# Two adaptive layers mixing attention, S5 and retention, then routed experts

A Trainium2 kernel in Tile, and a series of changes to it. Each change is traced through the code, then its result is given.

Each layer first mixes 256 tokens by attention, an S5 state-space scan and retention, then routes them to 32 experts that run as rounds of two or four. In `mixing`, steps are registered with `at(g, ...)` under a group number and `run(g)` traces them between the matmuls of the large products. `manual_schedule` holds PE to the order of the code, and in the routing part of `moe` VectorE too; elsewhere VectorE, and throughout ScalarE and the DMA queues, are ordered by Tile through data dependencies and tile slots. Work tiles share tags such as "b2", "y2" and "b1" with a fixed number of slots, and PSUM tiles come from `ps(tag)` with two banks a tag. In `experts`, tokens are gathered per block into `hg`, each round runs `slots`, `gate_up`, `turned` and `down`, and `scatter` takes the results held in `ys` back to token order.

## The inputs

The reference program's inputs, by name, type and shape:

~~~text
x: float32 [1, 256, 1024]
c: float32 [1, 1024]
norm1_g: float32 [2, 1024]
norm2_g: float32 [2, 1024]
w_ada: float32 [2, 1024, 6144]
b_ada: float32 [2, 6144]
w_in: float32 [2, 1024, 2816]
attn_rel_bias: float32 [2, 8, 192]
ssm_a_re: float32 [2, 16, 64]
ssm_a_im: float32 [2, 16, 64]
ssm_log_dt: float32 [2, 16]
ssm_b_re: float32 [2, 16, 64, 16]
ssm_b_im: float32 [2, 16, 64, 16]
ssm_c_re: float32 [2, 16, 16, 64]
ssm_c_im: float32 [2, 16, 16, 64]
ssm_d: float32 [2, 256]
ssm_w_glu: float32 [2, 256, 256]
ssm_b_glu: float32 [2, 256]
ret_gn_g: float32 [2, 256]
w_out: float32 [2, 1024, 1024]
moe_w_group: float32 [2, 1024, 4]
moe_b_group: float32 [2, 4]
moe_w_expert: float32 [2, 1024, 32]
moe_b_expert: float32 [2, 32]
moe_w_gate: float32 [2, 32, 1024, 256]
moe_w_up: float32 [2, 32, 1024, 256]
moe_w_down: float32 [2, 32, 256, 1024]
final_g: float32 [1024]
~~~

## The kernel

This version passes the check below. Parts that the changes do not touch are left out, as marked.

~~~python
import collections
import contextlib
import numpy as np
import concourse.bacc as bacc
import concourse.bass as bass
import concourse.tile as tile
from concourse import mybir
from concourse.bass_utils import run_bass_kernel_spmd
F32 = mybir.dt.float32
F32R = mybir.dt.float32r
BF16 = mybir.dt.bfloat16
I32 = mybir.dt.int32
AF = mybir.ActivationFunctionType
ALU = mybir.AluOpType
AX = mybir.AxisListType
L = 2
S = 256
D = 1024
NE = 32
CAP = 64
FIX, HEAVY, LIGHT = 6, 6, 32
DYN = NE - FIX
ORDER = ["fixed"] * 3 + ["light", "heavy"] * 3 + ["light"] * 2
EPS = 1e-6
PRIO = 200
NW = 7
# ... lines 27 to 34 left out
PAR, NPAR = _cols([("bglu", 2), ("dskip", 2), ("gng", 2), ("bre", 256), ("bim", 256), ("cre", 256), ("cim", 256),
                   ("wglu", 512)])
PRB, NPRB = _cols([("rb", 40), ("wr", 320)])
CST, NCST = _cols([("c", 8), ("g1n", 16), ("g2n", 16), ("bada", 96), ("are", 16), ("aim", 16), ("ldt", 16),
                   ("ident", 128), ("tri", 128), ("iota", 64), ("d8", 8), ("cos", 64), ("sin", 64),
                   ("decay", 16), ("fg", 8)])
def body(tc, I, O):
    nc = tc.nc
    V, G, A, PE, SP = nc.vector, nc.gpsimd, nc.scalar, nc.tensor, nc.sync
    with tc.tile_pool(name="cp", bufs=1) as cp, tc.tile_pool(name="ring", bufs=NW) as ring, \
            tc.tile_pool(name="pp", bufs=2, space=bass.MemoryType.PSUM) as pp:
        cnt = [0]
        def nm(s):
            cnt[0] += 1
            return f"{s}_{cnt[0]}"
        BUFS = {"mix": {"early": 3, "b2": 13, "bT": 2, "r4": 2, "big": 2, "b4": 4, "y2": 8, "b1": 6, "wh": 5,
# ... lines 51 to 53 left out
        FIRST = {"mix": {"early", "par", "b2", "bT", "uT", "r4"}, "moe": {"ring2"}, "prep": set()}
        now = []
        @contextlib.contextmanager
        def phase(name):
            with tc.tile_pool(name=nm(name), bufs=1, reuse_waits="tile") as a, \
                    tc.tile_pool(name=nm(name), bufs=1, reuse_waits="tile") as b:
                now[:] = name, a, b
                yield
        def sb(shape, tag, dt=F32):
            name, a, b = now
            return (a if tag in FIRST[name] else b).tile(shape, dt, name=nm(tag), tag=tag, bufs=BUFS[name].get(tag, 1))
        def tagged(tag):
            return lambda shape, dt=F32: sb(shape, tag, dt)
        b4, b2, y2, b1_ = (tagged(t) for t in ("b4", "b2", "y2", "b1"))
        def big(dt=F32):
            return sb([128, 2048], "big", dt)
        def early(dt=F32):
            return sb([128, 2048], "early", dt)
        def ps(tag):
            return pp.tile([128, 512], F32, name=nm(tag), tag=tag, bufs=2)
        def wload(src, t=None):
            if t is None:
                t = ring.tile([128, 2048], F32, name=nm("w"), tag="w")
            SP.dma_start(t, src)
            return t
        def load_ada(l, g, k, t=None):
            return wload(I["w_ada"][l, k * 128:(k + 1) * 128, g * 2048:(g + 1) * 2048], t)
        ahead = {}
        def load_win(l, i):
            return ahead.pop((l, i), None) or wload(I["win"][l, i])
        def load_wout(l, j):
            t = ring.tile([128, 2048], F32, name=nm("w"), tag="w")
# ... lines 86 to 89 left out
        def wslot():
# ... lines 91 to 94 left out
            if i < NW2 + NW:
                return ring.tile([128, 2048], F32, name=nm("w"), tag="w")
            return sb([128, 2048], "ring3")
        def load_gu(l, e, h):
            t = wslot()
            src = I["wgu"][l, e, h] if isinstance(e, int) else I["wgu"][l, bass.ds(e, 1), h].rearrange("o p n -> (o p) n")
            SP.dma_start(t, src)
            return t.rearrange("p (k n) -> p k n", k=4)
        def load_wd(l, e):
            t = wslot().rearrange("p (f n) -> p f n", f=2)
            src = I["moe_w_down"][l, e] if isinstance(e, int) else \
                I["moe_w_down"][l, bass.ds(e, 1)].rearrange("o r n -> (o r) n")
            SP.dma_start(t, src.rearrange("(f p) n -> p f n", p=128))
            return t.rearrange("p f (h n) -> p f h n", h=2)
# ... lines 109 to 113 left out
        def part_wd(l, e, f, h):
            t = y2([128, 512])
            A.dma_start(t, I["moe_w_down"][l, e, f * 128:(f + 1) * 128, h * 512:(h + 1) * 512])
            return t
        cst = cp.tile([128, NCST], F32, name="cst")
        A.dma_start(cst, I["cst"])
        ada0 = [load_ada(0, 0, k) for k in range(8)]
        x = cp.tile([128, 2, 1024], F32, name="x")
        A.dma_start(x, I["x"].rearrange("o (t p) d -> p (o t) d", p=128))
        par, prb = {}, {}
        def load_par(l, eng):
            par[l] = sb([128, NPAR], "par")
            eng.dma_start(par[l], I["par"][l])
        def load_prb(l, eng):
            prb[l] = cp.tile([128, NPRB], F32, name=f"prb{l}", tag="prb")
            eng.dma_start(prb[l], I["prb"][l])
        load_prb(0, A)
        def C(n):
            return cst[:, CST[n][0]:CST[n][1]]
        def Pm(l, n):
            if n in PRB:
                return prb[l][:, PRB[n][0]:PRB[n][1]]
            if n in PAR:
                return par[l][:, PAR[n][0]:PAR[n][1]]
            w = (CST[n][1] - CST[n][0]) // L
            return cst[:, CST[n][0] + l * w:CST[n][0] + (l + 1) * w]
        ident = C("ident")
        mhalf = cp.tile([128, 4], F32, name="mhalf")
        G.memset(mhalf, -0.5)
        ones_bf = cp.tile([128, 128], BF16, name="ones_bf")
        G.memset(ones_bf, 1.0)
        tri_bf = cp.tile([128, 128], BF16, name="tri_bf")
        V.tensor_copy(tri_bf, C("tri"))
        th = cp.tile([128, 8], F32, name="cth")
        A.activation(th, C("c"), AF.Tanh, scale=0.5)
        c1 = cp.tile([128, 8], F32, name="cc1")
        V.scalar_tensor_tensor(c1, th, 1.0, C("c"), op0=ALU.add, op1=ALU.mult)
        V.tensor_scalar(c1, c1, 0.5, None, op0=ALU.mult)
        modT = [cp.tile([128, 48], F32, name=f"modT{l}") for l in range(L)]
        def ada_mm(acc, k, w):
            for t in range(4):
                PE.matmul(acc[32 * t:32 * t + 32, :], c1[:, k:k + 1].to_broadcast([128, 32]), w[:, t * 512:(t + 1) * 512],
                          start=(k == 0), stop=(k == 7), tile_position=(0, 32 * t))
# ... lines 157 to 173 left out
        def ada_row(acc):
            row = y2([128, 512])
            A.activation(row, acc, AF.Copy)
            return row
        gates, bias_row = {}, {}
        def ada_gate(l, g, acc):
            row = y2([128, 512])
            V.tensor_tensor(row, acc, bias_row.pop((l, g)), op=ALU.add)
            gr = gates[l, g] = b4([128, 1024]) if g == 1 else cp.tile([128, 1024], F32, name=nm("gr2"), tag="gr2")
# ... lines 183 to 186 left out
        def ada_biased(l, g, row):
            tp = ps("tr")
            for f in range(4):
                PE.transpose(tp[:, f * 128:(f + 1) * 128], row[:, f * 128:(f + 1) * 128], ident)
            V.tensor_copy(modT[l][:, g * 16:(g + 1) * 16].rearrange("p (t f) -> p t f", t=4),
                          tp.rearrange("p (f t r) -> p t f r", f=4, t=4)[:, :, :, 0])
# ... lines 193 to 199 left out
        def mod(l, i):
            return modT[l][:, i * 8:(i + 1) * 8]
# ... lines 202 to 215 left out
        def row_squares(ss, h, t, scr):
            A.activation(scr, x[:, t, h * 512:(h + 1) * 512], AF.Square, accum_out=ss[:, t, h:h + 1])
# ... lines 218 to 235 left out
        def round_(dst, src, scale):
            MAGIC = 12582912.0
            V.tensor_scalar(dst, src, scale, MAGIC, op0=ALU.mult, op1=ALU.add)
            V.tensor_scalar(dst, dst, -MAGIC, None, op0=ALU.add)
        LN2H, LN2L = 0.693359375, -2.12194440e-4
        COEF = [1.0 / 5040, 1.0 / 720, 1.0 / 120, 1.0 / 24, 1.0 / 6, 0.5, 1.0]
# ... lines 242 to 267 left out
        TWO_PI = 6.283185307179586
# ... lines 269 to 271 left out
        PI = 3.1415925
        def mod2pi(dst, src, n):
# ... lines 274 to 277 left out
            V.tensor_scalar(dst, dst, PI, -PI, op0=ALU.min, op1=ALU.max)
        def sincos(sn, cs, ang, half, neg=False):
            A.activation(sn, ang, AF.Sin, scale=(-1.0 if neg else 1.0))
            A.activation(half, ang, AF.Sin, scale=0.5)
            V.tensor_tensor(half, half, half, op=ALU.mult)
            V.tensor_scalar(cs, half, -2.0, 1.0, op0=ALU.mult, op1=ALU.add)
        fine_c = cp.tile([128, 16, 16], F32, name="fine_c")
        fine_s = cp.tile([128, 16, 16], F32, name="fine_s")
        crs_c = cp.tile([128, 16, 16], F32, name="crs_c")
        crs_s = cp.tile([128, 16, 16], F32, name="crs_s")
        radius = cp.tile([128, 16], F32, name="radius")
        co_re = cp.tile([128, 16], F32, name="co_re")
        co_im = cp.tile([128, 16], F32, name="co_im")
# ... lines 291 to 368 left out
        def s5(l, prep, uT, yT):
            E_, z_, end = {}, {}, {}
            def tables(st):
                q = l * 8 + st
                E = E_[st] = b2([128, 2, 256])
# ... lines 374 to 387 left out
            def inner(st0):
                bus = [ps("sc").rearrange("p (h s) -> p h s", h=2) for _ in range(2)]
                for c in range(2):
                    for i, bu in enumerate(bus):
                        o, h = 32 * ((st0 + i) % 4), st0 // 4
                        PE.matmul(bu[:, c], prep[0][c][o:o + 32, h, :], uT[o:o + 32, h, :], start=True, stop=True,
                                  tile_position=(o, 0))
                for i, bu in enumerate(bus):
                    scan(st0 + i, bu)
            def scan(st, bu):
                q = l * 8 + st
                E = E_.pop(st)
                m1 = b2([128, 2, 256])
                m2 = b2([128, 2, 256])
                V.tensor_tensor(m1, bu, E[:, 0, None, :].to_broadcast([128, 2, 256]), op=ALU.mult)
                V.tensor_tensor(m2, bu, E[:, 1, None, :].to_broadcast([128, 2, 256]), op=ALU.mult)
                V.tensor_tensor(m1[:, 0], m1[:, 0], m2[:, 1], op=ALU.subtract)
                V.tensor_tensor(m1[:, 1], m1[:, 1], m2[:, 0], op=ALU.add)
                w = m2
                r = radius[:, q:q + 1].to_broadcast([128, 256])
                for c in range(2):
                    V.tensor_tensor_scan(w[:, c], r, m1[:, c], 0.0, ALU.mult, ALU.add)
                z1 = b2([128, 2, 256])
                z2 = m1
                V.tensor_tensor(z1, w, E[:, 0, None, :].to_broadcast([128, 2, 256]), op=ALU.mult)
                V.tensor_tensor(z2, w, E[:, 1, None, :].to_broadcast([128, 2, 256]), op=ALU.mult)
                z_[st] = z1, z2
            def outer(h):
                if h == 0:
                    end["y"] = ps("ac").rearrange("p (h s) -> p h s", h=2)
                for i in range(4):
                    for j in range(4):
                        st = 4 * h + j
                        z1, z2 = z_[st]
                        w = (Pm(l, "cre"), Pm(l, "cre"), prep[1], Pm(l, "cim"))[i][:, st * 32:st * 32 + 32]
                        z = (z1[:, 0], z2[:, 1], z1[:, 1], z2[:, 0])[i]
                        PE.matmul(end["y"][32 * j:32 * j + 32, h, :], w, z, start=(i == 0), stop=(i == 3),
                                  tile_position=(0, 32 * j))
                for j in range(4):
                    del z_[4 * h + j]
            def finish():
                v = b2([128, 2, 256])
                for h in range(2):
                    V.scalar_tensor_tensor(v[:, h], uT[:, h], Pm(l, "dskip")[:, h:h + 1], end["y"][:, h],
                                           op0=ALU.mult, op1=ALU.add)
                t = b2([128, 2, 256])
                V.tensor_tensor(t, v, v, op=ALU.mult)
                V.tensor_scalar(t, t, 0.044715, 1.0, op0=ALU.mult, op1=ALU.add)
                V.tensor_tensor(t, t, v, op=ALU.mult)
                A.activation(t, t, AF.Tanh, scale=0.7978845608028654)
                V.tensor_scalar(v, v, 0.25, None, op0=ALU.mult)
                tf = t.rearrange("p h s -> p (h s)")
                vf = v.rearrange("p h s -> p (h s)")
                V.scalar_tensor_tensor(vf, tf, 1.0, vf, op0=ALU.add, op1=ALU.mult)
                end["v"] = v, t, tf, vf
            def glu():
                v, t, tf, vf = end["v"]
                zp = ps("sc").rearrange("p (h s) -> p h s", h=2)
                wg = Pm(l, "wglu").rearrange("p (k n) -> p k n", k=2)
                for f in range(2):
                    for k in range(2):
                        PE.matmul(zp[:, f], wg[:, k, f * 128:(f + 1) * 128], v[:, k], start=(k == 0), stop=(k == 1))
                for f in range(2):
                    A.activation(t[:, f], zp[:, f], AF.Tanh, bias=prep[2][:, f:f + 1])
                V.scalar_tensor_tensor(tf, tf, 1.0, vf, op0=ALU.add, op1=ALU.mult)
                A.activation(yT[0][:, 4:6, :], t, AF.Copy)
                G.tensor_tensor(yT[1][:, 4:6, :], t, yT[0][:, 4:6, :].bitcast(F32), op=ALU.subtract)
            return tables, inner, outer, finish, glu
        def attention(l, qT, kT, v, bias, yT):
            s_, p_ = {}, {}
            def scores(hp):
                scs = [ps("sc") for _ in range(2)]
                for a, b, q0, k1 in ((0, 256, 128, 256), (256, 384, 0, 128)):
                    for j, sc in enumerate(scs):
                        o = slice(64 * j, 64 * j + 64)
                        PE.matmul(sc[:, a:b], qT[o, hp, q0:q0 + 128], kT[o, hp, 0:k1], start=True, stop=True,
                                  tile_position=(64 * j, 0))
                for j, sc in enumerate(scs):
                    softmax(2 * hp + j, sc)
            def softmax(h, sc):
                s = s_[h] = y2([128, 512])
                mx = sb([128, 2], "mx")
# ... lines 470 to 487 left out
            def mix(hp):
                op = ps("ac")
                pT = [p_.pop(2 * hp + j) for j in range(2)]
                for t in range(2):
                    for j in range(2):
                        o, hc = 64 * j, slice((2 * hp + j) * 64, (2 * hp + j) * 64 + 64)
                        q, k = ((slice(0, 256), slice(0, 256)), (slice(128, 256), slice(256, 384)))[t]
                        PE.matmul(op[o:o + 64, q], v[:, t, hc], pT[j][:, k], start=(t == 0), stop=(t == 1),
                                  tile_position=(0, o), skip_group_check=True)
                A.activation(yT[0][:, hp, :], op[:, 0:256], AF.Copy)
                V.tensor_tensor(yT[1][:, hp, :], op[:, 0:256], yT[0][:, hp, :].bitcast(F32), op=ALU.subtract)
            return scores, turn, mix
        def retention(prep, qkr, vgr, yT):
            cos = C("cos").rearrange("p (t f) -> p t f", t=2)
            sin = C("sin").rearrange("p (t f) -> p t f", t=2)
            T_ = {}
            def start():
                T_["q"], T_["k"] = (y2([128, 2, 256]) for _ in range(2))
                T_["s"] = [y2([128, 512])[:, 0:384] for _ in range(4)]
            def rope(t):
                a = T_["a", t] = y2([128, 16, 32])
                b = y2([128, 8, 2, 32])
# ... lines 510 to 518 left out
            def turn(t):
                af = T_.pop(("a", t)).rearrange("p h f -> p (h f)")
                tp = ps("tr")
                for c in range(4):
                    PE.transpose(tp[:, c * 128:(c + 1) * 128], af[:, c * 128:(c + 1) * 128], ident)
                tk = slice(t * 128, (t + 1) * 128)
                for i, n in enumerate("qk"):
                    A.activation(T_[n][:, :, tk], tp[:, i * 256:(i + 1) * 256].rearrange("p (c s) -> p c s", c=2), AF.Copy)
            def scores(c):
                scs = [ps("sc") for _ in range(2)]
                kTr, qTr = T_["k"], T_["q"]
                for a, b, k0, q0 in ((0, 256, 0, 0), (256, 384, 128, 128)):
                    for j, sc in enumerate(scs):
                        o = slice(64 * j, 64 * j + 64)
                        PE.matmul(sc[:, a:b], kTr[o, c, k0:k0 + 128], qTr[o, c, q0:256], start=True, stop=True,
                                  tile_position=(64 * j, 0))
                for j, sc in enumerate(scs):
                    s = T_["s"][2 * c + j]
                    d = [C("decay")[:, t * 8 + 4 + 2 * c + j:][:, 0:1] for t in range(2)]
                    for t in range(2):
                        q = slice(256 * t, 256 * t + 128)
                        V.scalar_tensor_tensor(s[:, q], sc[:, q], d[t], C("tri"), op0=ALU.mult, op1=ALU.mult)
                    A.activation(s[:, 128:256], sc[:, 128:256], AF.Copy, scale=d[0])
            def mix(t):
                sT = T_["s"]
                yp = ps("tr")
                for h in range(4):
                    ye, vc = yp[:, h * 64:(h + 1) * 64], slice(h * 64, (h + 1) * 64)
                    PE.matmul(ye, sT[h][:, t * 128:(t + 1) * 128], vgr[:, 0, vc], start=True, stop=(t == 0))
                    if t:
                        PE.matmul(ye, sT[h][:, 256:384], vgr[:, 1, vc], start=False, stop=True)
                y = b1_([128, 4, 64])
                V.tensor_tensor(y, yp[:, 0:256].rearrange("p (h e) -> p h e", h=4),
                                C("decay")[:, t * 8:t * 8 + 4].unsqueeze(2).to_broadcast([128, 4, 64]), op=ALU.mult)
                mu = sb([128, 4], "rmu")
                V.tensor_reduce(mu, y, axis=AX.X, op=ALU.add)
                V.tensor_scalar(mu, mu, 1.0 / 64, None, op0=ALU.mult)
                V.tensor_tensor(y, y, mu.unsqueeze(2).to_broadcast([128, 4, 64]), op=ALU.subtract)
                sq = b1_([128, 4, 64])
                V.tensor_tensor(sq, y, y, op=ALU.mult)
                var = sb([128, 4], "rvar")
                V.tensor_reduce(var, sq, axis=AX.X, op=ALU.add)
                V.tensor_scalar(var, var, 1.0 / 64, EPS, op0=ALU.mult, op1=ALU.add)
                r = rsqrt(var, 4, "rv")
                V.tensor_tensor(y, y, r.unsqueeze(2).to_broadcast([128, 4, 64]), op=ALU.mult)
                tg = T_["g", t] = b1_([128, 256])
                gr = vgr[:, t, 256:512]
                A.activation(tg, gr, AF.Tanh, scale=0.5)
                V.scalar_tensor_tensor(tg, tg, 1.0, gr, op0=ALU.add, op1=ALU.mult)
                V.tensor_tensor(tg, tg, y.rearrange("p h e -> p (h e)"), op=ALU.mult)
            def out(t):
                tg = T_.pop(("g", t))
                tp = ps("tr")
                for c in range(2):
                    PE.transpose(tp[:, c * 128:(c + 1) * 128], tg[:, c * 128:(c + 1) * 128], ident)
                tk = slice(t * 128, (t + 1) * 128)
                for c in range(2):
                    yc, gn = tp[:, c * 128:(c + 1) * 128], prep[3][:, c:c + 1]
                    A.activation(yT[0][:, 6 + c, tk], yc, AF.Copy, scale=gn)
                    V.scalar_tensor_tensor(yT[1][:, 6 + c, tk], yc, gn, yT[0][:, 6 + c, tk].bitcast(F32),
                                           op0=ALU.mult, op1=ALU.subtract)
            return start, rope, turn, scores, mix, out
        par_ = [0]
        lo_eng = [V, G]
        def split_w(w):
            par_[0] += 1
            with tc.high_priority(offset=PRIO):
                wh = sb([128, 2, 512], "wh", F32R)
                A.activation(wh[:, 0], w, AF.Copy)
                lo_eng[par_[0] % len(lo_eng)].tensor_tensor(wh[:, 1], w, wh[:, 0].bitcast(F32), op=ALU.subtract)
            return wh
        THREE = ((0, 0), (0, 1), (1, 0))
        def product(a, get_w, ks, turned, evac, step, banks=None, last=True):
            pt = banks or [ps("mm") for _ in range(2)]
            n = len(ks)
            whs = {}
            def half(i, t):
                k = ks[i]
                first, end = banks is None and i == 0, last and i == n - 1
                if turned:
                    for f in range(2):
# ... lines 600 to 607 left out
            def done(t):
                with tc.high_priority(offset=PRIO):
                    evac(t, pt[t])
            for i in range(n):
                whs[i] = split_w(get_w(ks[i]))
                half(i, 0)
                if not last or i < n - 3:
                    half(i, 1)
                elif i == n - 1:
                    done(0)
                    for j in range(n - 3, n):
                        half(j, 1)
                    done(1)
                step(i)
            return pt
        def mixing(l, pre, xn, r4):
            todo = collections.defaultdict(list)
            def at(g, f, *args):
                todo[g].append((f, args))
            def run(g):
                for f, args in todo.pop(g, ()):
                    f(*args)
            with tc.manual_schedule(engines={mybir.EngineType.PE}):
                lo_eng[:] = [V]
                early_ada = sum((l, "ada", j) in ahead for j in range(16))
                for j in range(early_ada):
                    ada_slot(l, j)
                wu = load_win(l, 0).rearrange("p (k n) -> p k n", k=8)
                load_par(l, SP)
                uT = sb([128, 2, 256], "uT")
                yT = [big(F32R).rearrange("p (c s) -> p c s", c=8) for _ in range(2)]
                prep = []
                tables, inner, outer, finish, glu = s5(l, prep, uT, yT)
                whu = [split_w(wu[:, k:k + 2].rearrange("p k n -> p (k n)")) for k in range(0, 8, 2)]
                if l:
# ... lines 643 to 663 left out
                for k2 in range(4):
                    for k in (0, 1):
                        for f in range(2):
                            fs = slice(k * 256 + f * 128, k * 256 + (f + 1) * 128)
                            for m, (x_, w_) in enumerate(THREE):
                                PE.matmul(pu[:, f * 256:(f + 1) * 256], whu[k2][:, w_, fs], h2[x_][:, 2 * k2 + k],
                                          start=k2 + k + m + f == 0, stop=k2 + k + m == 6, skip_group_check=True)
                A.activation(uT.rearrange("p f s -> p (f s)"), pu, AF.Copy)
                prep.extend(pre())
                win = {}
                def get_win(b):
# ... lines 675 to 679 left out
                    return get
                for st in range(0, 8, 2):
                    for i in range(2 if st else 0):
                        at(4 * st - 4 + i, tables, st + i)
                    at(2 + 4 * st, inner, st)
                for h in range(2):
                    at(18 + 15 * h, outer, h)
                at(35, finish)
                at(39, glu)
                for j in range(early_ada, 16):
                    g = 2 + int((j - early_ada) * 36 / (16 - early_ada))
                    at(g, ada_slot, l, j)
                    if j % 8 == 7:
                        at(g + 1, lambda i: ada_biased(l, i, ada_acc[l, i]), 1 + j // 8)
                qkr, vgr = r4
                start, rope, rturn, rscores, rmix, rout = retention(prep, qkr, vgr, yT)
                at(7, start)
                at(8, rope, 0)
                at(8, rope, 1)
                at(11, rturn, 0)
                at(12, rturn, 1)
                for c in range(2):
                    at(14 + c, rscores, c)
                at(17, rmix, 0)
                at(18, rmix, 1)
                at(28, rout, 0)
                at(29, rout, 1)
                qT = b4([128, 4, 256])
                kT = b4([128, 4, 256])
                v = b4([128, 2, 512])
                att = {}
                def attend():
                    bias = [sb([128, 1024], "r4").rearrange("p (h k) -> p h k", h=4) for _ in range(2)]
                    for i, b in enumerate(bias):
                        SP.dma_start(b, I["bias"][l, :, i * 1024:(i + 1) * 1024].rearrange("p (h k) -> p h k", h=4))
                        G.memset(b.rearrange("p h (j k) -> p h j k", j=2)[0:64, :, 1, 64:128], -1e30)
# ... lines 716 to 721 left out
                def to_token(dst):
                    return lambda t, p: A.activation(dst[:, t], p, AF.Copy)
                def to_q(t, p):
                    A.activation(qT[:, 2 * t:2 * t + 2, :], p.rearrange("p (f s) -> p f s", f=2), AF.Copy, scale=0.125)
                def to_k(t, p):
                    A.activation(kT[:, 2 * t:2 * t + 2, :], p.rearrange("p (f s) -> p f s", f=2), AF.Copy)
# ... lines 728 to 737 left out
                def out_w(h):
                    return lambda k: wo[k // 2][:, k % 2, h * 512:(h + 1) * 512]
                def out_chunk(k):
                    bank[:] = product(yT, out_w(0), [k], False, None, lambda i: None, banks=list(bank) or None, last=False)
                fill = [(out_chunk, (k,)) for k in (6, 7, 4, 5)]
                def next_fill():
                    if fill:
                        f, args = fill.pop(0)
                        f(*args)
# ... lines 747 to 764 left out
                ss = cp.tile([128, 2, 2], F32, name=nm("ss"), tag="ss")
# ... lines 766 to 772 left out
        def route_prep(l):
            wr = Pm(l, "wr").rearrange("p (k n) -> p k n", k=8)
            sh2 = mod(l, 3)
            a2 = a2s[l] = cp.tile([128, 8], F32, name=nm("a2"), tag="a2")
# ... lines 777 to 780 left out
            lc = cp.tile([40, 1], F32, name=nm("lc"), tag="lc")
# ... lines 782 to 784 left out
        def route_bias(l):
            p = ps("tr")
            PE.matmul(p[:, 0:40], rbs[l].to_broadcast([40, 128]), ident[0:40, 0:40], start=True, stop=True)
            V.tensor_tensor(Pm(l, "rb"), Pm(l, "rb"), p[:, 0:40], op=ALU.add)
        def route(l, filler, scaled):
# ... lines 790 to 798 left out
            def logits(h, t):
                for c in range(4):
                    PE.matmul(pl[:, t * 40:(t + 1) * 40], xT[h, t][:, c * 128:(c + 1) * 128], wr[:, 4 * h + c, :],
                              start=(h + c + t == 0), stop=(h == 1 and c == 3), skip_group_check=True)
# ... lines 803 to 826 left out
            def flat(a):
                return a.rearrange("p n e -> p (n e)")
            def wide(a):
                return a.unsqueeze(2).to_broadcast([128, 10, 8])
# ... lines 831 to 846 left out
            def experts_of(a, w):
                return a.rearrange("p (t g) e -> p t g e", t=2)[:, :, 0:4, 0:w]
# ... lines 849 to 903 left out
                def sorted_(dst, src):
                    V.tensor_tensor(tmp, oh, src[:, None, :].to_broadcast(sq), op=ALU.mult)
                    V.tensor_reduce(dst, tmp, axis=AX.X, op=ALU.add)
# ... lines 907 to 923 left out
            return posm, comb, cmi, r, weights, order, less
        def matrix(D_, at, pos, w):
            n = pos.shape[2]
            for t in range(2):
                V.tensor_tensor(D_[:, t, at:at + n * w].rearrange("p (e s) -> p e s", s=w),
                                C("iota")[:, None, 0:w].to_broadcast([128, n, w]),
                                pos[:, t].unsqueeze(2).to_broadcast([128, n, w]), op=ALU.is_equal)
        def experts(posm, comb, xhi, xlo, a2, sh2, gr2, l, ahead=True, D0=None, between=None, order=None, more=True,
                    late=None):
            hg, Dm = {}, {}
            rounds = []
            if ahead:
                numi, posd, comd = order
                _, num = nc.values_load_multi_w_load_instructions(
                    numi[0:1, :], engines=(mybir.EngineType.SP,), min_val=FIX, max_val=NE - 1,
                    skip_runtime_bounds_check_because="sums of a permutation's 0/1 rows times FIX..NE-1")
                at_ = {"fixed": 0, "heavy": FIX, "light": FIX + HEAVY}
                for r, kind in enumerate(ORDER):
                    i, n, w = at_[kind], *((4, LIGHT) if kind == "light" else (2, CAP))
                    at_[kind] += n
                    blk, po = (0, r) if i < FIX else (1 + (r - FIX // 2) // 4, (r - FIX // 2) % 4)
                    j = slice(i - FIX, i - FIX + n) if i >= FIX else slice(i, i + n)
                    pos, cmb = (posd[:, :, j], comd[:, :, j]) if i >= FIX else (posm[:, :, j], comb[:, :, j])
                    rounds.append((blk, po * 128, w, pos, cmb, [num[e - FIX] if i >= FIX else e for e in range(i, i + n)]))
            else:
                for r in range(16):
                    j = slice(2 * r, 2 * r + 2)
                    rounds.append((r // 4, r % 4 * 128, CAP, posm[:, :, j], comb[:, :, j], [2 * r, 2 * r + 1]))
            last = {r[0]: i for i, r in enumerate(rounds)}
            def gather(blk):
                Dm[blk] = b4([128, 2, 512], F32R)
                for b, po, w, pos, _, _ in rounds:
                    if b == blk:
                        matrix(Dm[blk], po, pos, w)
                gathered(blk, slice(0, rounds[last[blk]][1] + 128), 1)
            def gathered(blk, ss, n):
                pc = {}
                w = ss.stop - ss.start
                for c0 in range(0, 8, n):
                    for i in range(0, 4, 2):
                        for c in range(c0, c0 + n):
                            if i == 0:
                                pc[c] = ps(("tr", "ac")[c // 2 % 2])[:, 0:w]
                            cs = slice(c * 128, (c + 1) * 128)
                            for t in range(2):
                                PE.matmul(pc[c], (xlo if i else xhi)[:, t, cs], Dm[blk][:, t, ss],
                                          start=(i + t == 0), stop=(i + t == 3))
                    for c in range(c0, c0 + n):
                        if (blk, c) not in hg:
                            hg[blk, c] = b2([128, 512])
                        h = hg[blk, c][:, ss]
                        if c % 2 or n > 1 and c in (0, 2):
                            A.activation(h, pc[c], AF.Identity, bias=sh2[:, c:c + 1], scale=a2[:, c:c + 1])
                        else:
                            V.tensor_scalar(h, pc[c], a2[:, c:c + 1], sh2[:, c:c + 1], op0=ALU.mult, op1=ALU.add)
            def slots(r):
                blk, po, w, _, cmb, es = rounds[r]
                Dc = b1_([128, 2, 128])
                for t in range(2):
                    G.tensor_tensor(Dc[:, t].rearrange("p (e s) -> p e s", s=w),
                                    Dm[blk][:, t, po:po + 128].bitcast(F32).rearrange("p (e s) -> p e s", s=w),
                                    cmb[:, t].unsqueeze(2).to_broadcast([128, len(es), w]), op=ALU.mult)
                tp = ps("tr")
                for t in range(2):
                    PE.transpose(tp[:, t * 128:(t + 1) * 128], Dc[:, t], ident)
                cw = sb([128, 1], "cw")
                V.tensor_reduce(cw, tp[:, 0:256], axis=AX.X, op=ALU.add)
                sT = b1_([128, 256], F32R)
                V.tensor_scalar(sT, tp[:, 0:256], 0.0, None, op0=ALU.is_gt)
                return cw, sT
            loaded = {}
            def loads(r):
                es = rounds[r][5]
                loaded["gu", r] = [[load_gu(l, e, h) for e in es] for h in range(2)]
                loaded["wd", r] = [load_wd(l, e) for e in es]
            def gate_up(r, cw):
                blk, po, w, _, _, es = rounds[r]
                gu = ps("mm")
                if ahead:
                    ws = loaded.pop(("gu", r), None) or [[load_gu(l, e, h) for e in es] for h in range(2)]
                for k, j in [(k, j) for k in range(8) for j in range(len(es))] if ahead else \
                        [(k, j) for j in range(len(es)) for k in range(8)]:
                    o = w * j
                    PE.matmul(gu[o:o + w, :], hg[blk, k][:, po + o:po + o + w],
                              ws[k // 4][j][:, k % 4] if ahead else part_gu(l, es[j], k),
                              start=(k == 0), stop=(k == 7), tile_position=(0, o))
                si = b1_([128, 256])
                A.activation(si, gu[:, 0:256], AF.Silu)
                act = b1_([128, 256])
                V.scalar_tensor_tensor(act, gu[:, 256:512], cw, si, op0=ALU.mult, op1=ALU.mult)
                return act
            def turned(act):
# ... lines 1016 to 1018 left out
                aT = b1_([128, 256])
                A.activation(aT, tq[:, 0:256], AF.Copy)
                return aT
            def down(r, aT):
                _, _, w, _, _, es = rounds[r]
                yp = [ps("sc") for _ in range(2)]
                if ahead:
                    wd = loaded.pop(("wd", r), None) or [load_wd(l, e) for e in es]
                for h, f, j in [(h, f, j) for h in range(2) for f in range(2) for j in range(len(es))] if ahead else \
                        [(h, f, j) for j in range(len(es)) for h in range(2) for f in range(2)]:
                    o = w * j
                    PE.matmul(yp[h][o:o + w, :], aT[:, f * 128 + o:f * 128 + o + w],
                              wd[j][:, f, h] if ahead else part_wd(l, es[j], f, h),
                              start=(f == 0), stop=(f == 1), tile_position=(0, o))
                return yp
            def outputs(yp, end=False):
                out = []
                for h in range(2):
                    y = y2([128, 512]) if end else sb([128, 512], "y")
                    V.tensor_tensor(y, yp[h], gr2[:, h * 512:(h + 1) * 512], op=ALU.mult)
                    if end:
                        out.append((y, None))
                        continue
                    yh = y2([128, 512], F32R)
                    A.activation(yh, y, AF.Copy)
                    yl = y2([128, 512], F32R)
                    V.tensor_tensor(yl, y, yh.bitcast(F32), op=ALU.subtract)
                    out.append((yh, yl))
                return out
            def scatter(sT, ys):
                for h, (yh, yl) in enumerate(ys):
                    hs = slice(h * 512, (h + 1) * 512)
                    for t in range(2):
                        p = ps(("ac", "tr")[h])
                        to = sT[:, t * 128:(t + 1) * 128]
                        if yl is None:
                            PE.matmul(p, to.bitcast(F32), yh, start=True, stop=True)
                        else:
                            PE.matmul(p, to, yh, start=True, stop=False)
                            PE.matmul(p, to, yl, start=False, stop=True)
# ... lines 1059 to 1066 left out
            sTs, ys, aT = {}, {}, {}
            def downs(r, end=False):
                ys[r] = outputs(down(r, aT.pop(r)), end)
            def scatters(n):
                for r in sorted(ys)[:len(ys) - n]:
                    scatter(sTs.pop(r), ys.pop(r))
            def run(rs):
                with tc.manual_schedule(engines={mybir.EngineType.PE}):
                    for r in rs:
                        blk, po, _, _, _, es = rounds[r]
                        if r == 0:
                            Dm[0] = D0
                            gathered(0, slice(0, 256), 4)
                        elif po == 0:
                            for q in list(aT):
                                downs(q)
                            scatters(1)
                            gather(blk)
                        cw, sTs[r] = slots(r)
                        act = gate_up(r, cw)
                        if r == 0:
                            gathered(0, slice(256, rounds[last[0]][1] + 128), 1)
                        scatters(0)
                        for q in list(aT):
                            downs(q)
                        aT[r] = turned(act)
                        if late and r == len(rounds) - 2:
                            late()
                        if len(es) == 4:
                            downs(r, r == len(rounds) - 1)
                            scatters(1)
                    for q in list(aT):
                        downs(q)
                    scatters(0)
            half = last[1] + 1
            run(range(half))
            loads(half)
            between()
            run(range(half, len(rounds)))
        def moe(l, more):
            gr2 = gates[l, 2]
            turn[0] = 0
            nxt = [(k, load_ada(l + 1, 0, k, wslot())) for k in range(8)] if more else []
            acc = ps("ac") if more else None
            def filler(n):
                for k, w in nxt[:n]:
                    ada_mm(acc, k, w)
                    if k == 7:
                        ada_finish(l + 1, 0, ada_row(acc))
                del nxt[:n]
            sh2, a2 = mod(l, 3), a2s[l]
            xhi = big(F32R).rearrange("p (t d) -> p t d", t=2)
            xlo = big(F32R).rearrange("p (t d) -> p t d", t=2)
            def scaled(r):
                for t in range(2):
                    for h in range(2):
                        hs = slice(h * 512, (h + 1) * 512)
                        if t and h:
                            G.tensor_scalar(xhi[:, t, hs], x[:, t, hs], r[:, t:t + 1], None, op0=ALU.mult)
                        else:
                            A.activation(xhi[:, t, hs], x[:, t, hs], AF.Copy, scale=r[:, t:t + 1])
            with tc.manual_schedule(engines={mybir.EngineType.PE, mybir.EngineType.DVE}):
                posm, comb, cmi, r, weights, order, less = route(l, filler, scaled)
                D0 = b4([128, 2, 512], F32R)
                matrix(D0, 0, posm[:, :, 0:4], CAP)
                for h in range(2):
                    hs = slice(h * 512, (h + 1) * 512)
                    for t in range(2):
                        V.scalar_tensor_tensor(xlo[:, t, hs], x[:, t, hs], r[:, t:t + 1], xhi[:, t, hs].bitcast(F32),
                                               op0=ALU.mult, op1=ALU.subtract)
                matrix(D0, 4 * CAP, posm[:, :, 4:FIX], CAP)
            weights()
            ordered = order()
            def overflow():
                n = nc.values_load(cmi[0:1, 0:1], min_val=0, max_val=S)
                with tc.If(n > CAP):
                    posr = sb([128, 2, 32], "posr")
                    V.tensor_tensor(posr, posm, less.unsqueeze(1).to_broadcast([128, 2, 32]), op=ALU.add)
                    with tc.For_i(0, S // CAP, 1):
                        V.tensor_scalar(posr, posr, -float(CAP), None, op0=ALU.add)
                        experts(posr, comb, xhi, xlo, a2, sh2, gr2, l, ahead=False)
            fg = []
            def late():
                fg.append(big())
                for h in range(2):
                    along(cst[:, CST["fg"][0]:CST["fg"][1]], fg[0], h)
            experts(posm, comb, xhi, xlo, a2, sh2, gr2, l, D0=D0, between=overflow, order=ordered, more=more,
                    late=None if more else late)
            if not more:
                final(fg[0])
            if more:
                fetch(l + 1)
# ... lines 1159 to 1177 left out
        def fetch(n):
            for j in range(5):
                ahead[n, "ada", j] = load_ada(n, 1, j)
            ahead[n, 0] = load_win(n, 0)
# ... lines 1182 to 1218 left out
    def col(a, n):
        return a.reshape(n, 128).T
    def states(a):
        return a.reshape(L, 8, 2, 64).transpose(2, 3, 0, 1).reshape(128, 16)
# ... lines 1223 to 1255 left out
    def cols(l, a, b):
        return w[l][:, a:b].reshape(8, 128, b - a).transpose(1, 0, 2)
# ... lines 1258 to 1276 left out
def kernel(**inputs):
    arrays = prepare(inputs)
    nc = bacc.Bacc("TRN2", target_bir_lowering=False, num_devices=1, dynamic_dma_scratch_size=1024)
    I = {}
    feed = {}
    for n, a in arrays.items():
        a = np.ascontiguousarray(a)
        feed[f"in_{n}_dram"] = a
        I[n] = nc.dram_tensor(f"in_{n}_dram", a.shape, mybir.dt.from_np(a.dtype), kind="ExternalInput").ap()
    O = {"out": nc.dram_tensor("out_0_dram", (1, S, D), F32, kind="ExternalOutput").ap()}
# ... lines 1287 to 1291 left out
~~~

## The check

Each version is built for the chip and then run in the instruction-level simulator with its race detector on. The run must end, and the outputs must be finite and agree with the reference within bounds. A version can fail by a data race (a PSUM bank conflict among them), a semaphore race, a deadlock, NaN or inf, wrong values, a read of memory that it has not written, or a refusal by the build. The simulator fills memory that was never written with NaN and refuses most reads of bytes that still belong to an earlier tile. Tile gives a tile its slot at its first write; tiles of one tag take their slots in the order in which the code first writes them, while other ready work may be reordered; a deadlock over slots is found when the kernel is built.

## Change 1, to the kernel above

~~~diff
--- before.py
+++ after.py
@@ -399,8 +399,9 @@
                 E = E_.pop(st)
                 m1 = b2([128, 2, 256])
                 m2 = b2([128, 2, 256])
-                V.tensor_tensor(m1, bu, E[:, 0, None, :].to_broadcast([128, 2, 256]), op=ALU.mult)
-                V.tensor_tensor(m2, bu, E[:, 1, None, :].to_broadcast([128, 2, 256]), op=ALU.mult)
+                with tc.high_priority(offset=PRIO):
+                    V.tensor_tensor(m1, bu, E[:, 0, None, :].to_broadcast([128, 2, 256]), op=ALU.mult)
+                    V.tensor_tensor(m2, bu, E[:, 1, None, :].to_broadcast([128, 2, 256]), op=ALU.mult)
                 V.tensor_tensor(m1[:, 0], m1[:, 0], m2[:, 1], op=ALU.subtract)
                 V.tensor_tensor(m1[:, 1], m1[:, 1], m2[:, 0], op=ALU.add)
                 w = m2
@@ -442,7 +443,7 @@
                 end["v"] = v, t, tf, vf
             def glu():
                 v, t, tf, vf = end["v"]
-                zp = ps("sc").rearrange("p (h s) -> p h s", h=2)
+                zp = ps("ac").rearrange("p (h s) -> p h s", h=2)
                 wg = Pm(l, "wglu").rearrange("p (k n) -> p k n", k=2)
                 for f in range(2):
                     for k in range(2):
@@ -535,10 +536,10 @@
                 for j, sc in enumerate(scs):
                     s = T_["s"][2 * c + j]
                     d = [C("decay")[:, t * 8 + 4 + 2 * c + j:][:, 0:1] for t in range(2)]
+                    A.activation(s[:, 128:256], sc[:, 128:256], AF.Copy, scale=d[0])
                     for t in range(2):
                         q = slice(256 * t, 256 * t + 128)
                         V.scalar_tensor_tensor(s[:, q], sc[:, q], d[t], C("tri"), op0=ALU.mult, op1=ALU.mult)
-                    A.activation(s[:, 128:256], sc[:, 128:256], AF.Copy, scale=d[0])
             def mix(t):
                 sT = T_["s"]
                 yp = ps("tr")
@@ -572,10 +573,11 @@
                 for c in range(2):
                     PE.transpose(tp[:, c * 128:(c + 1) * 128], tg[:, c * 128:(c + 1) * 128], ident)
                 tk = slice(t * 128, (t + 1) * 128)
-                for c in range(2):
-                    yc, gn = tp[:, c * 128:(c + 1) * 128], prep[3][:, c:c + 1]
-                    A.activation(yT[0][:, 6 + c, tk], yc, AF.Copy, scale=gn)
-                    V.scalar_tensor_tensor(yT[1][:, 6 + c, tk], yc, gn, yT[0][:, 6 + c, tk].bitcast(F32),
+                ycs = [(6 + c, tp[:, c * 128:(c + 1) * 128], prep[3][:, c:c + 1]) for c in range(2)]
+                for c, yc, gn in ycs:
+                    A.activation(yT[0][:, c, tk], yc, AF.Copy, scale=gn)
+                for c, yc, gn in ycs:
+                    V.scalar_tensor_tensor(yT[1][:, c, tk], yc, gn, yT[0][:, c, tk].bitcast(F32),
                                            op0=ALU.mult, op1=ALU.subtract)
             return start, rope, turn, scores, mix, out
         par_ = [0]
@@ -627,6 +629,11 @@
             def run(g):
                 for f, args in todo.pop(g, ()):
                     f(*args)
+            def soon(f):
+                def g(*args):
+                    with tc.high_priority(offset=PRIO):
+                        f(*args)
+                return g
             with tc.manual_schedule(engines={mybir.EngineType.PE}):
                 lo_eng[:] = [V]
                 early_ada = sum((l, "ada", j) in ahead for j in range(16))
@@ -683,16 +690,16 @@
                         at(4 * st - 4 + i, tables, st + i)
                     at(2 + 4 * st, inner, st)
                 for h in range(2):
-                    at(18 + 15 * h, outer, h)
-                at(35, finish)
-                at(39, glu)
+                    at(22 + 13 * h, outer, h)
+                at(36, finish)
+                at(40, glu)
                 for j in range(early_ada, 16):
                     g = 2 + int((j - early_ada) * 36 / (16 - early_ada))
                     at(g, ada_slot, l, j)
                     if j % 8 == 7:
                         at(g + 1, lambda i: ada_biased(l, i, ada_acc[l, i]), 1 + j // 8)
                 qkr, vgr = r4
-                start, rope, rturn, rscores, rmix, rout = retention(prep, qkr, vgr, yT)
+                start, rope, rturn, rscores, rmix, rout = map(soon, retention(prep, qkr, vgr, yT))
                 at(7, start)
                 at(8, rope, 0)
                 at(8, rope, 1)
@@ -991,16 +998,11 @@
                 sT = b1_([128, 256], F32R)
                 V.tensor_scalar(sT, tp[:, 0:256], 0.0, None, op0=ALU.is_gt)
                 return cw, sT
-            loaded = {}
-            def loads(r):
-                es = rounds[r][5]
-                loaded["gu", r] = [[load_gu(l, e, h) for e in es] for h in range(2)]
-                loaded["wd", r] = [load_wd(l, e) for e in es]
             def gate_up(r, cw):
                 blk, po, w, _, _, es = rounds[r]
                 gu = ps("mm")
                 if ahead:
-                    ws = loaded.pop(("gu", r), None) or [[load_gu(l, e, h) for e in es] for h in range(2)]
+                    ws = [[load_gu(l, e, h) for e in es] for h in range(2)]
                 for k, j in [(k, j) for k in range(8) for j in range(len(es))] if ahead else \
                         [(k, j) for j in range(len(es)) for k in range(8)]:
                     o = w * j
@@ -1023,7 +1025,7 @@
                 _, _, w, _, _, es = rounds[r]
                 yp = [ps("sc") for _ in range(2)]
                 if ahead:
-                    wd = loaded.pop(("wd", r), None) or [load_wd(l, e) for e in es]
+                    wd = [load_wd(l, e) for e in es]
                 for h, f, j in [(h, f, j) for h in range(2) for f in range(2) for j in range(len(es))] if ahead else \
                         [(h, f, j) for j in range(len(es)) for h in range(2) for f in range(2)]:
                     o = w * j
@@ -1100,7 +1102,6 @@
                     scatters(0)
             half = last[1] + 1
             run(range(half))
-            loads(half)
             between()
             run(range(half, len(rounds)))
         def moe(l, more):
~~~

The change raises the priority of retention's steps and two multiplies in `scan`, reorders evacuations, takes `zp` from tag "ac", moves `outer`, `finish` and `glu` later, and drops `loads`. Two things are to be checked: whether the "b2" slots suffice while `z_` tiles await the later `outer(0)`, and whether `zp` obtains an "ac" bank without PE waiting on its own later work.

Each state keeps two "b2" tiles in `z_`, `z1` and `z2 = m1`, until `outer` reads them, and "b2" has 13 slots in "mix". With `outer(0)` at key 22, `inner(4)` at key 18 meets eight `z_` tiles and the `E` tiles of states 4 and 5; state 4's `m1`, `m2` and `z1` make 13. State 4 then gives back `E` and `m2`, so state 5's `m1` and `m2` fit and both `bu` banks are read. State 5's `z1` waits. `outer(0)` reads only states 0 to 3, and the next `E` tiles are first needed by `inner(6)` at key 26. So PE reaches key 22 and eight slots come free.

"ac" has two banks. `outer(1)` completes `end["y"]` at key 35, and `finish` at key 36 reads it into the `v` that `zp`'s matmuls at key 40 need. Attention's `op` is emptied by a ScalarE copy and a VectorE subtract that need no later matmul. The last `ada_slot` comes no later than key 35. So `zp` gets its bank from work already issued on PE.

Verdict: it passes the check.

Result: the version passed the check.

## Change 2, to the kernel above

~~~diff
--- before.py
+++ after.py
@@ -1023,7 +1023,7 @@
                 _, _, w, _, _, es = rounds[r]
                 yp = [ps("sc") for _ in range(2)]
                 if ahead:
-                    wd = loaded.pop(("wd", r), None) or [load_wd(l, e) for e in es]
+                    wd = [load_wd(l, e) for e in es]
                 for h, f, j in [(h, f, j) for h in range(2) for f in range(2) for j in range(len(es))] if ahead else \
                         [(h, f, j) for j in range(len(es)) for h in range(2) for f in range(2)]:
                     o = w * j
@@ -1100,7 +1100,6 @@
                     scatters(0)
             half = last[1] + 1
             run(range(half))
-            loads(half)
             between()
             run(range(half, len(rounds)))
         def moe(l, more):
~~~

The change removes the `loads(half)` call ahead of `between()` and makes `down` always load its own `wd` tiles. Two things are to be checked: whether round `half` gets all its `gu` and `wd` tiles from the loads inside `gate_up` and `down`, and whether the new order of `wslot` first writes lets every slot be released before its next load needs it.

`ORDER` puts rounds 3 to 6 in block 1, so `last[1]` is 6 and `half` is 7, a light round with four experts. `loaded` now stays empty, so `loaded.pop(("gu", r), None)` gives None and `gate_up` builds eight tiles, two halves of four experts. `down` builds four `wd` tiles. Round 7 thus loads all twelve, with the same `num` entries as before, and their matmuls read the lists just built.

In `loads(half)` the calls to `wslot` were eight for `gu`, then four for `wd`. In round 7 `aT` is empty, so no other `down` comes between `gate_up(7)` and `downs(7)`, and the order is again eight, then four. In `between`, `experts` runs with `ahead=False`, and `if ahead:` guards both lists there. Every load therefore follows the same earlier tile in its slot.

PE reads tiles in that order too: `ws[k // 4][j]` uses the first four tiles for `k` below 4 and the second four after. A load waits for the matmuls of its slot's earlier tile, which stand earlier on PE, and the light rounds 3 and 5 already load their tiles in this way.

Verdict: it passes the check.

Result: the version passed the check.

## Change 3, on top of change 1

~~~diff
--- before.py
+++ after.py
@@ -1080,14 +1080,12 @@
                             Dm[0] = D0
                             gathered(0, slice(0, 256), 4)
                         elif po == 0:
+                            scatters(0)
                             for q in list(aT):
                                 downs(q)
-                            scatters(1)
                             gather(blk)
                         cw, sTs[r] = slots(r)
                         act = gate_up(r, cw)
-                        if r == 0:
-                            gathered(0, slice(256, rounds[last[0]][1] + 128), 1)
                         scatters(0)
                         for q in list(aT):
                             downs(q)
@@ -1095,8 +1093,8 @@
                         if late and r == len(rounds) - 2:
                             late()
                         if len(es) == 4:
+                            scatters(0)
                             downs(r, r == len(rounds) - 1)
-                            scatters(1)
                     for q in list(aT):
                         downs(q)
                     scatters(0)
~~~

The change moves or widens the `scatters` calls around `downs` in `run` and removes the second `gathered` call of round 0. Two things are to be checked: whether each pending `ys` and `sTs` entry is scattered once with its slots freed in time, and whether all columns of `hg[0, c]` that `gate_up` reads in the fixed rounds are written beforehand.

`scatters` pops each round from `ys` and `sTs`, so a round is scattered once. At round 3 `scatters(0)` takes round 1 before `downs(2)` adds round 2, and the call after `gate_up(3)` takes that. In a light round `scatters(0)` stands before `downs`, and the next round or the end of `run` takes what remains. One round at most is pending when `outputs` writes, so this place holds.

Rounds 0, 1 and 2 lie in block 0 at `po` 0, 128 and 256. `gathered(0, slice(0, 256), 4)` first writes each `hg[0, c]`, a "b2" tile of 512 columns, and fills columns 0 to 255 only. In `run`, `gather` is called for later blocks, not for block 0, and the removed call wrote columns 256 to 383.

Rounds 0 and 1 read within the written half. In round 2, `hg[blk, k][:, po + o:po + o + w]` with `o` 0 and `w` 64 reads columns 256 to 319. No instruction has written those bytes for this tile; they still belong to an earlier tile, so the matmul's read is refused.

Verdict: it reads memory that it has not written, or goes out of bounds.

Result: the version read memory that it had not written, or went out of bounds.

~~~text
RuntimeError: Attempt to read data for sbuf tensor b2_430_2144 (id: 364) accessed memory that's potentially conflicting with
  - big_61_336 (line 64, 
~~~
